# A change to a kernel

A Trainium2 kernel in Tile. Each change is traced through the code before it is run; then its result is given, and at the end why.

## The inputs

From the reference program:

~~~python
D_MODEL = 1024
BATCH = 1
SEQ = 2048
DEPTH = 1
DEC_BATCH = 8
DEC_SEQ = 8
PAST_LEN = 16384
PAGE_SIZE = 128
MIX_WIDTH = D_MODEL
RET_HEADS = 4
RET_DK = (MIX_WIDTH // 2) // RET_HEADS
RET_DV = RET_DK
RET_W = RET_HEADS * RET_DK
HG_HEADS = 4
HG_DK = (MIX_WIDTH - RET_W) // HG_HEADS
HG_DV = HG_DK
HG_W = HG_HEADS * HG_DK
IN_COLS = 4 * RET_W + 4 * HG_W
D_FF = 4 * D_MODEL
CHUNK = 64
ROPE_BASE = 10000.0
NORM_EPS = 1e-6
kernel_name = "retnet_hgrn2_parallel_heads_step"
_drawn_inputs = setup_inputs
def setup_inputs(seed: int = 0) -> dict:
    key = jax.random.key(seed)
    ks = jax.random.split(key, 16)
    f32 = jnp.float32
    nrm = lambda k, shape, s: jax.random.normal(k, shape, f32) * s
    return {
        "x_prompt": nrm(ks[0], (BATCH, SEQ, D_MODEL), 1.0),
        "x_sample": nrm(ks[1], (DEC_BATCH, DEC_SEQ, D_MODEL), 1.0),
        "state_ret": nrm(ks[2], (DEPTH, DEC_BATCH, RET_HEADS, RET_DK, RET_DV), 0.3),
        "state_hgrn": nrm(ks[3], (DEPTH, DEC_BATCH, HG_HEADS, HG_DK, HG_DV), 0.3),
        "norm_mix_w": 1.0 + nrm(ks[4], (DEPTH, D_MODEL), 0.02),
        "w_in": nrm(ks[5], (DEPTH, D_MODEL, IN_COLS), D_MODEL ** -0.5),
        "ret_norm_w": 1.0 + nrm(ks[6], (DEPTH, RET_DV), 0.02),
        "hgrn_norm_w": 1.0 + nrm(ks[7], (DEPTH, HG_DV), 0.02),
        "lb_logits": nrm(ks[8], (DEPTH + 1, HG_W), 0.5),
        "w_out": nrm(ks[9], (DEPTH, MIX_WIDTH, D_MODEL), MIX_WIDTH ** -0.5),
        "norm_ffn_w": 1.0 + nrm(ks[10], (DEPTH, D_MODEL), 0.02),
        "w_up": nrm(ks[11], (DEPTH, D_MODEL, D_FF), D_MODEL ** -0.5),
        "w_down": nrm(ks[12], (DEPTH, D_FF, D_MODEL), D_FF ** -0.5),
        "final_norm_w": 1.0 + nrm(ks[13], (D_MODEL,), 0.02),
    }
def setup_inputs(seed=0):
    import zlib
    import numpy as np
    out = dict(_drawn_inputs(seed))
    spreads = {}
    factors = {'ret_norm_w': 6.779, 'hgrn_norm_w': 6.822, 'norm_ffn_w': 3.486, 'final_norm_w': 2.737}
    for name, (base, spread) in spreads.items():
        noise = np.random.default_rng([zlib.crc32(name.encode()), seed]).standard_normal(out[name].shape)
        drawn = base * np.exp(spread * noise) if base else spread * noise
        out[name] = __import__('jax').numpy.asarray(drawn.astype(out[name].dtype))
    for name, factor in factors.items():
        out[name] = (out[name] * factor).astype(out[name].dtype)
    return out
~~~

## The kernel

This version passes the check below. Parts that the changes do not touch are left out, as marked.

~~~python
import heapq
from collections import deque
from contextlib import ExitStack
import numpy as np
import concourse.bass as bass
from concourse import mybir
F32 = mybir.dt.float32
F32R = mybir.dt.float32r
U8 = mybir.dt.uint8
AF = mybir.ActivationFunctionType
ALU = mybir.AluOpType
P = 128
# ... lines 13 to 23 left out
C = 128
# ... lines 25 to 73 left out
def in_groups(sample, prompt):
    out = []
    for ns, p0, n in GROUPS:
        out += [sample[:ns], prompt[p0:p0 + n]]
# ... lines 78 to 118 left out
def lay_out_weights(w_in, w_out, w_up, w_down):
# ... lines 120 to 122 left out
    for part, p in in_blocks():
        if part != "v":
            w[i] = wi[:, :, part, p].transpose(1, 0, 2).reshape(P, WT)
            i += 1
            continue
# ... lines 128 to 132 left out
    for ps in (range(0, H - 1), range(H - 1, H)):
# ... lines 134 to 156 left out
class Kernel:
# ... lines 158 to 160 left out
    def at(self, when, fn, *a):
        heapq.heappush(self.agenda, (when, self.n_at, fn, a))
        self.n_at += 1
# ... lines 164 to 188 left out
    def weight(self, i):
        n = len(self.stream)
        while self.w_next < min(i + 1 + self.ahead, n):
            j = self.w_next
            e = self.stream[j]
            if e[0] == "p":
# ... lines 195 to 199 left out
                continue
# ... lines 201 to 215 left out
            self.second[j] = raw
# ... lines 217 to 223 left out
    def second_part(self, j):
        if j in self.second:
            hi, lo = self.wts[j]
            self.nc.vector.tensor_tensor(out=lo, in0=self.second.pop(j), in1=hi.bitcast(F32), op=ALU.subtract)
# ... lines 228 to 276 left out
    def cut(self, src, hi, lo, T, lag=0):
        self.tc.keep_in_program_order(self.nc.scalar.copy(hi[:, :T], src[:, :T]))
        second = lambda: self.nc.vector.tensor_tensor(out=lo[:, :T], in0=src[:, :T], in1=hi.bitcast(F32)[:, :T], op=ALU.subtract)
        self.later(lag, second) if lag else second()
# ... lines 281 to 294 left out
    def mm(self, cols=512):
        if self.pf is not None:
            return self.tile2()[:, 0, :cols]
        return self.pm.tile([P, 512], F32, tag="mm", name="mm")[:, :cols]
    def build(self):
        nc, tc, I = self.nc, self.tc, self.I
        with ExitStack() as ctx:
# ... lines 302 to 316 left out
            self.wts, self.second, self.kept = {}, {}, {}
# ... lines 318 to 337 left out
            for ns, p0, n in GROUPS:
                g = type("G", (), {})()
                g.i, g.ns, g.p0, g.n, g.T, g.off = len(gs), ns, p0, n, ns + n, off
# ... lines 341 to 377 left out
            self.finish(gs[0], begin=96, pace=10, wait=200, each=8)
            self.ffn(gs[1], lambda: self.prepare(gs[2], 8), 190)
            self.finish(gs[1], begin=96, pace=10, wait=200, each=8)
# ... lines 381 to 414 left out
        self.nc.tensor.matmul(ps, self.ones_r, hi, start=True, stop=False)
        self.nc.tensor.matmul(ps, self.ones_r, lo, start=False, stop=True)
# ... lines 417 to 553 left out
        sg = self.evacuated(g, pj) if start else self.normed(g, pj)
# ... lines 555 to 587 left out
    def values(self, g, p, b):
# ... lines 589 to 593 left out
        while left:
# ... lines 595 to 599 left out
            for i, s in enumerate(part):
                for kb in [*range(KS - 1), *range(KS, KB), KS - 1] if g.ns and s == 0 else range(KB):
                    hh, hl = g.h[kb]
                    cols = slice((kb % 4) * 256, (kb % 4 + 1) * 256)
                    wh, wl = w[kb // 4][0][:, cols], w[kb // 4][1][:, cols]
                    if g.ns and s == 0 and kb < KS:
# ... lines 606 to 613 left out
                        continue
# ... lines 615 to 644 left out
    def sample_out(self, g, po, v, AT, s0):
        nc = self.nc
        nc.tensor.matmul(po[:, 0:P], v, AT, start=True, stop=False)
        for i in range(2):
            for s in range(4):
                nc.tensor.matmul(po[:, 0:P], s0[i][:, s * P:(s + 1) * P], g.qm[i][:, s * P:(s + 1) * P],
# ... lines 651 to 663 left out
        ps = self.mm(2 * P)
# ... lines 665 to 679 left out
        for i in range(2):
            vm = self.getr()
            v = w[i].bitcast(F32)[:96, which * P:(which + 1) * P]
            self.nc.vector.tensor_tensor(out=vm[:96, :512].rearrange("p (s v) -> p s v", v=P),
                                         in0=v.unsqueeze(1).to_broadcast([96, 4, P]),
                                         in1=self.con[:96, C_SM:C_SM + 4].unsqueeze(2).to_broadcast([96, 4, P]), op=ALU.mult)
            out.append(vm)
        return out
    def sample_update(self, vm, kt, s0, which, h, decay):
        nc = self.nc
        dst = self.O["ret_s"] if which == 0 else self.O["hg_s"]
        for i in range(2):
            ps = self.mm()
            nc.tensor.matmul(ps, kt[:, i * P:(i + 1) * P], vm[i][:96, :512], start=True, stop=True)
            st = s0[i][:, :512]
            st3 = st.rearrange("p (s v) -> p s v", v=P)
            if which == 0:
                nc.vector.scalar_tensor_tensor(out=st, in0=st, scalar=decay, in1=ps, op0=ALU.mult, op1=ALU.add)
            else:
                nc.gpsimd.tensor_tensor(out=st3, in0=st3, in1=decay[:, 4 * i:4 * i + 4].unsqueeze(2).to_broadcast([P, 4, P]), op=ALU.mult)
                nc.vector.tensor_tensor(out=st, in0=st, in1=ps, op=ALU.add)
            nc.sync.dma_start(dst[4 * i:4 * i + 4, h].rearrange("s d v -> d s v"), st3)
    def transposes(self, src, cols, out, scale=None):
        nc = self.nc
        ps = self.mm(len(cols) * P)
        for j, c in enumerate(cols):
            nc.tensor.transpose(ps[:, j * P:(j + 1) * P], src[:, c], self.ident)
        if scale is None:
            nc.scalar.copy(out, ps)
        else:
            nc.scalar.activation(out, ps, AF.Copy, scale=scale)
    def seg_cols(self, g, seg):
        a = g.ns + C * seg[0]
        return (0 if g.ns and seg[0] == 0 else a), g.ns + C * (seg[-1] + 1)
    def mixer(self, g, p, b, t0):
        nc, T, n0 = self.nc, g.T, g.ns
        con, msk = self.con, self.msk
        n = g.n // C
        q, k, f = b["q"], b["k"], b["f"]
        rq, rk = b["rq"], b["rk"]
        cols = [slice(n0 + C * c, n0 + C * (c + 1)) for c in range(n)]
        x = {}
        at = lambda t, fn, *a: self.at(t0 + t, fn, *a)
        def logs():
            x["lf"], x["bb"] = self.get(), self.get()
            nc.scalar.activation(x["lf"][:, :T], f[:, :T], AF.Ln)
        def scans():
            lf, bb = x["lf"], x["bb"]
            for c in cols:
                nc.vector.tensor_tensor_scan(out=bb[:, c], data0=self.reset[:, :C], data1=lf[:, c], initial=0.0,
                                             op0=ALU.mult, op1=ALU.add)
            if n0:
                nc.vector.tensor_tensor_scan(out=bb[:, :NS], data0=self.reset[:, P:], data1=lf[:, :NS], initial=0.0,
                                             op0=ALU.mult, op1=ALU.add)
        def blocks(t, w, a):
            return t[:, a:T].rearrange("p (n h m) -> p n h m", h=2, m=w)
        def exponents(w):
            a = 0 if w < SLEN else n0
            dd = x["dd", w] = self.get()
            B4, D4 = blocks(x["bb"], w, a), blocks(dd, w, a)
            mid = B4[:, :, 0, w - 1:w].to_broadcast([P, (T - a) // (2 * w), w])
            nc.gpsimd.tensor_tensor(out=D4[:, :, 0, :], in0=mid, in1=B4[:, :, 0, :], op=ALU.subtract)
            nc.gpsimd.tensor_tensor(out=D4[:, :, 1, :], in0=B4[:, :, 1, :], in1=mid, op=ALU.subtract)
        def decays(w):
            a = 0 if w < SLEN else n0
            nc.scalar.activation(x["dd", w][:, a:T], x["dd", w][:, a:T], AF.Exp)
        def decayed(w):
            a = 0 if w < SLEN else n0
            qk = x["qk", w] = self.get()
            D4, Q4 = blocks(x["dd", w], w, a), blocks(qk, w, a)
            nc.vector.tensor_tensor(out=Q4[:, :, 0, :], in0=D4[:, :, 0, :], in1=blocks(k, w, a)[:, :, 0, :], op=ALU.mult)
            nc.vector.tensor_tensor(out=Q4[:, :, 1, :], in0=D4[:, :, 1, :], in1=blocks(q, w, a)[:, :, 1, :], op=ALU.mult)
        def kept(i, qk, sg):
            w = LEVELS[i]
            second = lambda t: t.rearrange("p (n h m) -> p n h m", h=2, m=w)[:, :, 1]
            if sg == 2:
                ps = self.mm(NS // 2).rearrange("p (n m) -> p n m", m=w)
                nc.tensor.matmul(ps, qk[:, :P], second(qk[:, :NS]), start=True, stop=True)
                nc.vector.copy_predicated(second(self.ATs[:, :NS]), second(msk[:, NLV + i, :NS]), ps)
                return
            seg, m = g.segs[sg], len(g.segs[sg])
            ps = self.mm(m * P // 2).rearrange("p (c n m) -> p c n m", c=m, m=w)
            for j, c in enumerate(seg):
                nc.tensor.matmul(ps[:, j], qk[:, cols[c]], second(qk[:, cols[c]]), start=True, stop=True)
            nc.vector.copy_predicated(self.AT[sg][:, :m].rearrange("p c (n h m) -> p c n h m", h=2, m=w)[:, :, :, 1],
                                      second(msk[:, i]).unsqueeze(1).to_broadcast([P, m, P // (2 * w), w]), ps)
        def own_products():
            x["own"] = self.get()
            nc.gpsimd.tensor_tensor(out=x["own"][:, :T], in0=k[:, :T], in1=q[:, :T], op=ALU.mult)
        def own_parts():
            x["own_hi"], x["own_lo"] = self.getr(), self.getr()
            self.cut(x["own"], x["own_hi"], x["own_lo"], T, 4)
        def own(sg):
            seg, m = g.segs[sg], len(g.segs[sg])
            a, e = self.seg_cols(g, seg)
            s0 = cols[seg[0]].start
            ps = self.mm(e - a)
            self.column_sums(ps, x["own_hi"][:, a:e], x["own_lo"][:, a:e])
            if a < s0:
                nc.vector.copy_predicated(self.ATs[:, :NS], msk[:, 2 * NLV - 1, :NS], ps[:, :NS])
            nc.vector.copy_predicated(self.AT[sg][:, :m], msk[:, NLV - 1].unsqueeze(1).to_broadcast([P, m, P]),
                                      ps[:, s0 - a:].rearrange("p (c t) -> p c t", t=P))
        odd = lambda t: t.rearrange("p (n h) -> p n h", h=2)[:, :, 1]
        even = lambda t: t.rearrange("p (n h) -> p n h", h=2)[:, :, 0]
        def next_products():
            x["next"] = self.get()
            nc.gpsimd.tensor_tensor(out=x["next"][:, :T // 2], in0=odd(f[:, :T]), in1=odd(q[:, :T]), op=ALU.mult)
        def next_keys():
            nc.vector.tensor_tensor(out=x["next"][:, :T // 2], in0=x["next"][:, :T // 2], in1=even(k[:, :T]), op=ALU.mult)
        def next_parts():
            x["next_parts"] = self.parts(x["next"][:, :T // 2], T // 2)
        def next_to():
            ps = self.mm(T // 2)
            self.column_sums(ps, *x["next_parts"])
            if n0:
                nc.vector.copy_predicated(odd(self.ATs[:, :NS]), odd(msk[:, 2 * NLV - 2, :NS]), ps[:, :NS // 2])
            for sg, seg in enumerate(g.segs):
                m, a = len(seg), cols[seg[0]].start // 2
                nc.vector.copy_predicated(self.AT[sg][:, :m].rearrange("p c (n h) -> p c n h", h=2)[:, :, :, 1],
                                          odd(msk[:, NLV - 2]).unsqueeze(1).to_broadcast([P, m, P // 2]),
                                          ps[:, a:a + m * P // 2].rearrange("p (c n) -> p c n", c=m))
        def corners(w, sg):
            nb = P // (2 * w)
            seg, m = g.segs[sg], len(g.segs[sg])
            qk = x["qk", w]
            ps = self.mm(m * nb * w)
            for j, c in enumerate(seg):
                for r in range(nb):
                    s0 = cols[c].start + 2 * w * r
                    nc.tensor.matmul(ps[0:w, (r * m + j) * w:(r * m + j + 1) * w], qk[:, s0:s0 + w], qk[:, s0 + w:s0 + 2 * w],
                                     start=True, stop=True)
            for r in range(nb):
                nc.scalar.copy(self.AT[sg][2 * w * r:2 * w * r + w, :m, 2 * w * r + w:2 * w * (r + 1)],
                               ps[0:w, r * m * w:(r + 1) * m * w].rearrange("p (c t) -> p c t", t=w))
        def quad_products():
            x["quad"] = self.get()
            Q4 = x["qk", 2][:, :T].rearrange("p (n h m) -> p n h m", h=2, m=2)
            shape = [P, T // 4, 2, 2]
            nc.vector.tensor_tensor(out=x["quad"][:, :T].rearrange("p (n i j) -> p n i j", i=2, j=2),
                                    in0=Q4[:, :, 1].unsqueeze(3).to_broadcast(shape),
                                    in1=Q4[:, :, 0].unsqueeze(2).to_broadcast(shape), op=ALU.mult)
        def quad_parts():
            x["quad_hi"], x["quad_lo"] = self.getr(), self.getr()
            self.cut(x["quad"], x["quad_hi"], x["quad_lo"], T, 3)
        def quad(sg):
            seg, m = g.segs[sg], len(g.segs[sg])
            a, e = self.seg_cols(g, seg)
            s0 = cols[seg[0]].start
            second = lambda t: t.rearrange("p (n h i) -> p n h i", h=2, i=2)[:, :, 1]
            ps = self.mm(e - a)
            self.column_sums(ps, x["quad_hi"][:, a:e], x["quad_lo"][:, a:e])
            p4 = ps.rearrange("p (n i j) -> p n i j", i=2, j=2)
            nb, nq = (s0 - a) // 4, P // 4
            for j, i in ((0, LEVELS.index(2)), (1, 0)):
                if nb:
                    nc.vector.copy_predicated(second(self.ATs[:, :NS]), second(msk[:, NLV + i, :NS]), p4[:, :nb, :, j])
                for c in range(m):
                    nc.vector.copy_predicated(second(self.AT[sg][:, c]), second(msk[:, i]),
                                              p4[:, nb + c * nq:nb + (c + 1) * nq, :, j])
        def level(i, sg):
            w = LEVELS[i]
            if w == 2:
                quad(sg)
            elif w >= 32:
                corners(w, sg)
            else:
                kept(i, x["qk", w], sg)
        def ret_scores(sg):
            if sg == 2:
                x["ats"] = self.get()[:, :P]
                ps = self.mm(P)
                nc.tensor.matmul(ps, rk[:, :P], rq[:, :P], start=True, stop=True)
                nc.vector.tensor_tensor(out=x["ats"], in0=ps, in1=con[:, C_RS + p * P:C_RS + (p + 1) * P], op=ALU.mult)
                return
            if sg == 0:
                x["atr"] = self.get()
            seg, m, c0 = g.segs[sg], len(g.segs[sg]), g.segs[sg][0] * P
            ps = self.mm(m * P)
            for j, c in enumerate(seg):
                nc.tensor.matmul(ps[:, j * P:(j + 1) * P], rk[:, cols[c]], rq[:, cols[c]], start=True, stop=True)
            nc.vector.tensor_tensor(out=x["atr"][:, c0:c0 + m * P].rearrange("p (c t) -> p c t", t=P), in0=ps.rearrange("p (c t) -> p c t", t=P),
                                    in1=con[:, C_RM + p * P:C_RM + (p + 1) * P].unsqueeze(1).to_broadcast([P, m, P]), op=ALU.mult)
        def ret_queries():
            nc.gpsimd.tensor_tensor(out=rq[:, n0:T].rearrange("p (c t) -> p c t", t=C), in0=rq[:, n0:T].rearrange("p (c t) -> p c t", t=C),
                                    in1=con[:, C_GQ + p * P:C_GQ + (p + 1) * P].unsqueeze(1).to_broadcast([P, n, C]), op=ALU.mult)
            if n0:
                nc.gpsimd.tensor_tensor(out=rq[:, :NS], in0=rq[:, :NS], in1=con[:, C_GS + p * NS:C_GS + (p + 1) * NS], op=ALU.mult)
        def turn(key, src, sg, cscale):
            scale = None if cscale is None else con[:, cscale + p:cscale + p + 1]
            if sg == 2:
                x[key, 2] = self.sample_keys(src, None if cscale is None else con[:, C_KSS + p:C_KSS + p + 1])
                return
            if sg == 0:
                x[key] = self.get()
            seg = g.segs[sg]
            self.transposes(src, [cols[c] for c in seg], x[key][:, seg[0] * P:(seg[-1] + 1) * P], scale)
        def end_exponents():
            kd = x["kd"] = self.get()
            for a, e, w in ((n0, T, C),) + (((0, n0, SLEN),) if n0 else ()):
                b3 = x["bb"][:, a:e].rearrange("p (n m) -> p n m", m=w)
                nc.gpsimd.tensor_tensor(out=kd[:, a:e].rearrange("p (n m) -> p n m", m=w),
                                        in0=b3[:, :, w - 1:w].to_broadcast([P, (e - a) // w, w]), in1=b3, op=ALU.subtract)
        def end_decays():
            x["eb"] = self.get()
            nc.scalar.activation(x["kd"][:, :T], x["kd"][:, :T], AF.Exp)
            nc.scalar.activation(x["eb"][:, :T], x["bb"][:, :T], AF.Exp)
        tt = lambda eng, o, i0, i1: eng.tensor_tensor(out=o[:, :T], in0=i0[:, :T], in1=i1[:, :T], op=ALU.mult)
        def heads():
            return (
                (0, self.S[:, p], rq, x["ktr"], lambda i, c: x["atr"][:, c * P:(c + 1) * P]),
                (1, self.S[:, H + p], q, x["kth"], lambda i, c: self.AT[i][:, c - g.segs[i][0]]),
            )
        def open_seg(i):
            if i == 0:
                g.o[p] = [self.get(), self.get()]
            x["po", i] = [self.pm.tile([P, 512], F32, tag="mm", name="po") for _ in range(2)]
        def sample_load(hd):
            x["s0", hd] = self.sample_states(hd, p)
            self.sample_queries(g, q if hd else rq)
        def sample(hd):
            if hd == 0:
                self.sample_out(g, x["po", 0][0], b["vs"][0], x["ats"], x["s0", 0])
            else:
                self.sample_out(g, x["po", 0][1], b["vs"][1], self.ATs, x["s0", 1])
        def sample_state(hd):
            last = x["eb"][:, :NS].rearrange("p (s j) -> p s j", j=SLEN)[:, :, SLEN - 1]
            self.sample_update(x["vm", hd], x["kth" if hd else "ktr", 2], x["s0", hd], hd, p, last if hd else GAM[p] ** SLEN)
        def outputs(i, c):
            first = g.p0 == 0 and c == 0
            a = self.seg_cols(g, g.segs[i])[0]
            for hd, S, qd, kt, am in heads():
                dst = x["po", i][hd][:, cols[c].start - a:cols[c].stop - a]
                nc.tensor.matmul(dst, b["vc"][c][hd], am(i, c), start=True, stop=first)
                if not first:
                    nc.tensor.matmul(dst, S, qd[:, cols[c]], start=False, stop=True)
        def states(c):
            first = g.p0 == 0 and c == 0
            ps = self.mm(2 * P)
            for hd, S, qd, kt, am in heads():
                nc.tensor.matmul(ps[:, hd * P:(hd + 1) * P], kt[:, c * P:(c + 1) * P], b["vc"][c][hd], start=True, stop=True)
            for hd, S, qd, kt, am in heads():
                psS = ps[:, hd * P:(hd + 1) * P]
                if first:
                    nc.vector.tensor_copy(S, psS)
                else:
                    dec = x["eb"][:, cols[c].stop - 1:cols[c].stop] if hd else GAM[p] ** C
                    nc.vector.scalar_tensor_tensor(out=S, in0=S, scalar=dec, in1=psS, op0=ALU.mult, op1=ALU.add)
        def gate(i, hd):
            a, e = self.seg_cols(g, g.segs[i])
            x["gate", i, hd] = self.gate_norm(g, x["po", i][hd], a, e, b["gh" if hd else "gr"], self.eps_h if hd else self.eps, g.o[p][hd])
        parts = range(3 if n0 else 2)
        step, late, chunk, wait = 13, 24, 7, 14
        at(0, logs)
        at(4, scans)
        at(40, own_products)
        at(50, own_parts)
        at(67, own, 0)
        at(70, own, 1)
        at(14, next_products)
        at(22, next_keys)
        at(25, next_parts)
        at(50, next_to)
        for i, w in enumerate(LEVELS):
            t = 6 + step * i
            at(t, exponents, w)
            at(t + 8, decays, w)
            at(t + 11, decayed, w)
            if w == 2:
                at(t + 16, quad_products)
                at(t + 20, quad_parts)
            for sg in (parts if 2 < w < SLEN else range(2)):
                at(t + late + 3 * sg + (wait if w == 2 else 9 if w >= 32 else 4), level, i, sg)
        for sg in parts:
            at(46 + 4 * sg, ret_scores, sg)
            at(60 + 4 * sg, turn, "ktr", rk, sg, C_KS)
        at(60, ret_queries)
        t = 6 + step * len(LEVELS)
        at(t, end_exponents)
        at(t + 8, end_decays)
        at(t + 12, tt, nc.vector, _Lazy(x, "kd"), _Lazy(x, "kd"), k)
        at(t + 14, tt, nc.gpsimd, q, q, _Lazy(x, "eb"))
        for sg in parts:
            at(t + 27 + 3 * sg, turn, "kth", _Lazy(x, "kd"), sg, None)
        t += 30
        at(t, open_seg, 0)
        if n0:
            at(t - 14, sample_load, 0)
            at(t - 20, lambda: x.update(vw=self.sample_values(g, b["vrows"])))
            for hd in range(2):
                at(t - 6 + 8 * hd, lambda hd=hd: x.update({("vm", hd): self.sample_blocks(x["vw"], hd)}))
            at(t + 1, sample, 0)
            at(t + 4, sample_state, 0)
            at(t + 6, sample_load, 1)
            at(t + 10, sample, 1)
            at(t + 13, sample_state, 1)
            t += 15
        for i, seg in enumerate(g.segs):
            if i:
                at(t, open_seg, i)
            for c in seg:
                at(t + 6, outputs, i, c)
                at(t + chunk, states, c)
                t += chunk
            at(t + 1, gate, i, 0)
            at(t + 1, gate, i, 1)
            at(t + 15, lambda i=i: x["gate", i, 0]())
            at(t + 20, lambda i=i: x["gate", i, 1]())
            t += 4
        if p == H - 1:
            at(t + 22, self.cut_heads, g, p)
        return t0 + t + 10
    def gate_norm(self, g, po, a, e, gate, eps, o):
        nc = self.nc
        n = e - a
        sq, og = self.get(), self.get()
        nc.scalar.activation(sq[:, :n], po[:, :n], AF.Square)
        hi, lo = self.parts(sq[:, :n], n)
        nc.vector.tensor_tensor(out=og[:, :n], in0=po[:, :n], in1=gate[:, a:e], op=ALU.mult)
        def rest():
            ps = self.mm(n)
            self.column_sums(ps, hi, lo)
            self.rsqrt(sq[:, :n], ps, sq[:, :n], eps, DK)
            nc.vector.tensor_tensor(out=o[:, a:e], in0=og[:, :n], in1=sq[:, :n], op=ALU.mult)
        return rest
    def cut_heads(self, g, p):
        g.oc[p] = []
        for hd in (1, 0):
            hi, lo = self.getr(), self.getr()
            self.cut(g.o[p][hd], hi, lo, g.T)
            g.oc[p].append((hi, lo))
    def pair(self, g, slab):
        return slab[:, :g.T].rearrange("p (i t) -> p i t", i=2)
    def matmul(self, *a, **k):
        self.nc.tensor.matmul(*a, **k)
        self.n_mm += 1
        if self.n_mm % 2 == 0:
            self.tick()
    def residual(self, g, when, beside):
        acts = [a for p in range(H - 1) for a in g.oc[p]]
        part = {}
        for j, n in enumerate(N_ORDER):
            if j == when:
                beside()
            x = self.x_block(g, n)
            pj = self.proj(g, self.take(2 * (H - 1)), acts)
            part[n] = self.get()
            self.nc.vector.tensor_tensor(out=self.v2(part[n], g), in0=pj, in1=self.v2(x, g), op=ALU.add)
        while H - 1 not in g.oc:
            self.tick()
        return part
    def plan_sums(self, sets, starts):
        nc, w = self.nc, self.I["w"]
        assert not self.side
        self.side = deque()
        def load(x, i, *names):
# ... lines 1035 to 1070 left out
    def prepare(self, g, pace):
# ... lines 1072 to 1075 left out
        for j, (name, v) in enumerate((name, v) for name in ("B11", "B21", "B22") for v in range(2)):
            first, second = self.halve(g, g.B[v], name, g.ops[v])
            self.later(pace * j, load, v, name)
            self.later(pace * j + 14, first)
            self.later(pace * j + 18, second)
    def halve(self, g, B, name, out):
# ... lines 1082 to 1084 left out
        def second():
            hi, lo = out[name]
            self.nc.vector.tensor_tensor(out=lo[:, :g.T], in0=B[name][:, :g.T], in1=hi.bitcast(F32)[:, :g.T],
                                         op=ALU.subtract)
        return first, second
# ... lines 1090 to 1106 left out
    def scale_residual(self, g, wait):
# ... lines 1108 to 1133 left out
        for k, (h, v, m) in enumerate((h, v, m) for h in range(2) for v in range(2) for m in range(2)):
            self.later(wait + 90 + 20 * k, load, v, m, h)
            self.later(wait + 110 + 20 * k, square, v, m, h)
            self.later(wait + 350 + 20 * k, scale, v, m, h)
        for h in range(2):
            self.later(wait + 280 + 10 * h, split, h)
            self.later(wait + 310 + 10 * h, mean, h)
        self.later(wait + 520, guard)
# ... lines 1142 to 1146 left out
        ps = self.mm(g.T // 2)
        self.column_sums(ps, *parts)
        return ps
    def squares(self, g, t, z):
        nc = self.nc
        g.u[t] = {}
        def square(q, done):
# ... lines 1154 to 1156 left out
            elif q == (1, 1):
# ... lines 1158 to 1164 left out
    def product(self, g, ps, op, first=True):
        hi, lo = self.next_weight()
        for i in range(2):
            for kb in range(KB // 2):
                ah, al = (self.pair(g, s)[:, kb % 2] for s in g.ops[kb // 2][op])
                cols = slice(i * 512 + kb * P, i * 512 + (kb + 1) * P)
                for j, (w, a) in enumerate(((hi, ah), (hi, al), (lo, ah))):
                    self.matmul(ps[i], w[:, cols], a, start=first and kb == 0 and j == 0,
# ... lines 1173 to 1224 left out
        def product(ps, first=True):
# ... lines 1226 to 1350 left out
    def ffn(self, g, nxt, wait=0):
        g.u = {}
        self.plan_operands(g)
        self.scale_residual(g, wait)
# ... lines 1355 to 1364 left out
    def finish(self, g, hs=(0, 1), last=False, begin=1, pace=4, wait=51, each=5):
# ... lines 1366 to 1397 left out
        for k, (np_, h) in enumerate(todo):
            self.later(begin + pace * k, square, np_, h)
            self.later(wait + each * k, out, np_, h)
        for h in hs:
            self.later(t1 + 2 * h, split, h)
            self.later(wait - 8 + 2 * h, factor, h)
# ... lines 1404 to 1410 left out
        self.nc.scalar.activation(t, ps, AF.Ln, scale=1.0 / D)
# ... lines 1412 to 1450 left out
                nc.tensor.matmul(x["ps"], self.ones_r, part, start=False, stop=False)
# ... lines 1452 to 1454 left out
            nc.tensor.matmul(x["ps"], self.ones, x[n][:, :w], start=n == 2, stop=n == 3)
# ... lines 1456 to 1465 left out
def kernel(**inputs):
# ... lines 1467 to 1472 left out
    for ns, p0, n in GROUPS:
# ... lines 1474 to 1508 left out
    for ns, p0, n in GROUPS:
# ... lines 1510 to 1522 left out
~~~

## The check

Each version is built for the chip and then run in the instruction-level simulator with its race detector on. The run must end, and the outputs must be finite and agree with the reference within bounds. A version can fail by a data race, a semaphore race, a deadlock, NaN or inf, wrong values, a read of memory that it has not written, or a refusal by the build. The simulator fills memory that was never written with NaN and refuses most reads of bytes that still belong to an earlier tile. Tile gives a tile its slot at its first write; tiles of one tag take their slots in the order in which the code first writes them, while other ready work may be reordered; a deadlock over slots is found when the kernel is built. The race detector takes semaphore waits and drains, with what follows from them, as order. Queue order serves between TensorE's matmuls and transposes, except in the row-tile case below; on another engine it does not order a compute instruction's write after an earlier compute instruction's read, whatever the distance. It also counts as data races, when nothing orders them, two engines on one PSUM bank and 32-partition quadrant, reads included; two matmuls from different row tiles of one tiling mode into one bank and quadrant; and two Pool instructions in which different Q7 cores both read or both write the same 16 partitions, the cores being counted from each operand's start partition. A wait on an engine's compute instruction covers its earlier compute instructions. Most reads of SBUF or PSUM bytes last written under another tensor's name are refused, padding included.

## Change 1, to the kernel above

~~~diff
--- before.py
+++ after.py
@@ -760,7 +760,12 @@
             seg, m = g.segs[sg], len(g.segs[sg])
             ps = self.mm(m * P // 2).rearrange("p (c n m) -> p c n m", c=m, m=w)
             for j, c in enumerate(seg):
-                nc.tensor.matmul(ps[:, j], qk[:, cols[c]], second(qk[:, cols[c]]), start=True, stop=True)
+                if w < 16:
+                    nc.tensor.matmul(ps[:, j], qk[:, cols[c]], second(qk[:, cols[c]]), start=True, stop=True)
+                    continue
+                for b in range(P // (2 * w)):
+                    s0, p0 = cols[c].start + 2 * w * b, 2 * w * b
+                    nc.tensor.matmul(ps[p0:p0 + w, j, b], qk[:, s0:s0 + w], qk[:, s0 + w:s0 + 2 * w], start=True, stop=True)
             nc.vector.copy_predicated(self.AT[sg][:, :m].rearrange("p c (n h m) -> p c n h m", h=2, m=w)[:, :, :, 1],
                                       second(msk[:, i]).unsqueeze(1).to_broadcast([P, m, P // (2 * w), w]), ps)
         def own_products():
~~~

### Trace

1. The diff has one hunk, in `kept`, on the path for `sg` 0 and 1. The single matmul per chunk `c` stays for `w < 16`. For `w >= 16`, a loop over `b in range(P // (2 * w))` issues smaller matmuls into `ps[p0:p0 + w, j, b]`, with `s0` the block's first column and `p0` its first partition. The buffers involved are the `mm` PSUM tile, `qk` (read) and, through the unchanged `copy_predicated`, `self.AT[sg]` and `msk` (read). No tag, semaphore or pool changes.

2. Which widths take the new branch? `level` sends `w == 2` to `quad`, `w >= 32` to `corners`, and the rest to `kept`. With power-of-two widths, only 16 reaches the new lines. The definition of `LEVELS` is left out. The `w >= 32` and `w < SLEN` tests, with blocks of `2 * w` in a 128-wide chunk, indicate a dyadic list that includes 16. Widths 4 and 8 run the old statement unchanged.

3. Does the new loop name `b` damage the parameter `b` of `mixer`? The assignment makes `b` local to `kept`. The other statements of `kept` use `qk`, `sg`, `w`, `seg`, `m`, `ps`, `cols`, `msk`, `g` and `self`, and none reads the dictionary. `p0` is likewise local. This closes.

4. Shapes at `w = 16`: `ps = self.mm(m * 64)` is viewed as `[128, m, 4, 16]`. For j = 0, b = 0, `s0 = cols[c].start` and `p0 = 0`. The stationary operand `qk[:, s0:s0 + 16]` is 128x16, the moving operand `qk[:, s0 + 16:s0 + 32]` is 128x16, and the output is `ps[0:16, 0, 0]`, 16x16. For b = 1 the output is `ps[32:48, 0, 1]`. For b = 3, `p0 = 96`, `s0 = start + 96`, and the output is `ps[96:112, 0, 3]`. The last column read is `start + 127`, inside the chunk.

5. Are these placements legal? The Trainium skill's TensorE page puts an output's column tile at start partition 0, 32, 64 or 96, and `p0` takes exactly those values. K stays 128, so all use the same rows and no pair comes from different row tiles. Each block matmul is a complete group with `start=True, stop=True`; nothing accumulates across them, so clearing the written-bits of a bank and quadrant loses no sum. The values in the written blocks equal those of the old product.

6. Which elements of `ps` now get written? Per chunk, the old matmul wrote 128 partitions by 64 columns. The four new ones write 4 x 16 x 16 = 1024 of 8192 elements. In column group b, only partitions 32b to 32b+15 are written. Partitions 16 to 31 receive nothing in any group. Partition 0 receives columns of group 0 only, and groups 1 to 3 remain untouched there.

7. What reads `ps`? `nc.vector.copy_predicated(..., second(msk[:, i]).unsqueeze(1).to_broadcast([P, m, P // (2 * w), w]), ps)` still passes the whole view: 128 partitions, m chunks, 4 groups, 16 columns. Could the mask make the rest harmless? The predicate selects what is stored into `self.AT[sg]`. The data operand's access pattern still names all 8192 elements per chunk, and the engine streams them.

8. Who last wrote those bytes? No line before the read clears the tile: `mm` returns either a fresh `pm.tile([P, 512], F32, tag="mm", name="mm")` or a `tile2` slice, and the only writers in `kept` are the block matmuls. The `mm` tag is shared with `ret_scores`, `transposes`, `corners`, `states` and others. Unwritten elements therefore hold an earlier tile's data, or never-written memory on a first use. The check refuses most reads of an earlier tile's bytes. `corners`, by contrast, reads only `ps[0:w, ...]`, the rows its matmuls wrote.

9. Do other faults come first? Tile follows the tile's accesses, so the matmuls precede the DVE read, and no race appears between the two engines on the bank. No new slot is requested, so no slot cycle arises. `sg == 2` returns before the changed lines.

10. Weighing: arithmetic, tile positions and ordering hold. The certain fault, on every schedule, is that at `w = 16` `copy_predicated` reads seven eighths of a PSUM view that nothing in this tile wrote. The mask would hide stale values from the result, but not the read itself. The forecast is a refused read of unwritten or earlier-tile bytes at the first `level` call with width 16.

Verdict before the run: it reads memory that it has not written, or goes out of bounds (chance of passing: 8 in 100).

### Result

The version read memory that it had not written, or went out of bounds.

~~~text
RuntimeError: Attempt to read data for psum tensor mm_776 (id: 18) accessed memory that's potentially conflicting with
  - mm_722 (line 298, 
~~~

## Trying a fix

Step 8 found it: mm_776 is the tile that `kept` reads whole at width 16, and its unwritten elements still belong to mm_722, allocated at line 298 in `mm`. The message is cut after that line number. The evacuation must read only the written blocks; zeroing would add writes.

~~~diff
--- before.py
+++ after.py
@@ -767,6 +767,13 @@
                     s0, p0 = cols[c].start + 2 * w * b, 2 * w * b
                     nc.tensor.matmul(ps[p0:p0 + w, j, b], qk[:, s0:s0 + w], qk[:, s0 + w:s0 + 2 * w], start=True, stop=True)
-            nc.vector.copy_predicated(self.AT[sg][:, :m].rearrange("p c (n h m) -> p c n h m", h=2, m=w)[:, :, :, 1],
-                                      second(msk[:, i]).unsqueeze(1).to_broadcast([P, m, P // (2 * w), w]), ps)
+            if w < 16:
+                nc.vector.copy_predicated(self.AT[sg][:, :m].rearrange("p c (n h m) -> p c n h m", h=2, m=w)[:, :, :, 1],
+                                          second(msk[:, i]).unsqueeze(1).to_broadcast([P, m, P // (2 * w), w]), ps)
+                return
+            for b in range(P // (2 * w)):
+                p0 = 2 * w * b
+                nc.vector.copy_predicated(self.AT[sg][p0:p0 + w, :m, p0 + w:p0 + 2 * w],
+                                          msk[p0:p0 + w, i, p0 + w:p0 + 2 * w].unsqueeze(1).to_broadcast([w, m, w]),
+                                          ps[p0:p0 + w, :, b])
         def own_products():
             x["own"] = self.get()
~~~

At width 16 each of four copies reads `ps[p0:p0 + w, :, b]`, exactly the 16 partitions and 16 columns per chunk that the matmuls wrote. Target and mask take the matching block, and all operands start at partition 0, 32, 64 or 96. No tile is added. The remaining risk is that the left-out mask also selects elements outside these blocks, or that a sliced pattern is refused; both look unlikely, since causal level blocks lie exactly there. Chance of passing: 90 in 100.

The patched version passed the check.

The pass confirms that narrowing the width-16 reads to the written blocks cures the refusal, and that no second fault stood behind it; the patched version was not run on a chip. The block matmuls stay, no order is added, and one copy per call becomes four. That the left-out `msk` selects nothing outside these blocks was inferred; the agreeing outputs support it. The message names `mm_722`, but does not show that all the unwritten elements belong to it, and its printed part does not name the line that read `mm_776`; that this is the width-16 copy in `kept` rests on the code and on the pass.

## Why change 1 failed

The deciding rule, in the stated check, is that most reads of bytes still belonging to an earlier tile are refused; a predicated copy's read of its data operand is among them, whatever a mask later drops. Before the change, the full-width matmul wrote all 128 partitions of every column that `copy_predicated` read.

On a chip the mask should discard the stale elements. The former full product held unwanted values in the same places, and the same mask expression kept them out; its contents are left out. Only the checker objects (not run on a chip).

The trace in hindsight. Steps 6 to 8 decided it, and they hold: the elements written are fewer than the elements read, and no line clears the tile in between.

Step 2 inferred that `LEVELS`, whose definition is left out, holds width 16. The refusal supports that, and so does the pass of the patched version, which alters only how width 16 is copied out. Step 8 left open whether the bytes were an earlier tile's or never written; the message settles it for an earlier tile, at least for some of them. That the first width-16 call is the one refused is likely, not printed.

To carry over. When matmuls into a PSUM tile are narrowed to diagonal blocks, check that every later reader of that tile reads only what has been written under that tile, either by narrowing the reader or by having the rest of the tile written first. A predicated copy still reads its whole data operand, masked elements included.
